# A change to a kernel

A Trainium2 kernel in raw Bass. Each change is traced through the code before it is run; then its result is given, and at the end why.

## The inputs

From the reference program:

~~~python
D_MODEL = 1024
BATCH = 1
SEQ = 1024
DEPTH = 2
N_MIXERS = 2
EPS = 1e-6
A_HEADS = 16
A_KV_HEADS = 4
A_HEAD_DIM = D_MODEL // A_HEADS
A_WIDTH = A_HEADS * A_HEAD_DIM
A_KV_WIDTH = A_KV_HEADS * A_HEAD_DIM
WINDOW = 128
BLOCK = WINDOW
A_IN = 2 * A_WIDTH + 2 * A_KV_WIDTH
B_HEADS = 8
B_HEAD_K = 128
B_HEAD_V = 128
B_KW = B_HEADS * B_HEAD_K
B_VW = B_HEADS * B_HEAD_V
CONV_WIDTH = 5
CHUNK = 64
B_IN = 2 * B_KW + 2 * B_VW + 4 * B_HEADS
kernel_name = "hybrid_swa_sink_alibi_gated_deltanet_bidir"
_drawn_inputs = setup_inputs
def setup_inputs(seed: int = 0) -> dict:
    key = jax.random.key(seed)
    ks = jax.random.split(key, 16)
    f32 = jnp.float32
    nrm = lambda k, shape, scale: jax.random.normal(k, shape, f32) * scale
    dt = jnp.exp(jax.random.uniform(ks[10], (2, B_HEADS), f32, np.log(1e-3), np.log(1e-1)))
    return {
        "x": jax.random.normal(ks[0], (BATCH, SEQ, D_MODEL), f32),
        "attn_norm": 1.0 + nrm(ks[1], (D_MODEL,), 0.02),
        "attn_w_in": nrm(ks[2], (D_MODEL, A_IN), D_MODEL ** -0.5),
        "attn_sink": nrm(ks[3], (A_HEADS,), 0.5),
        "attn_w_out": nrm(ks[4], (A_WIDTH, D_MODEL), A_WIDTH ** -0.5),
        "delta_norm": 1.0 + nrm(ks[5], (D_MODEL,), 0.02),
        "delta_w_in": nrm(ks[6], (D_MODEL, B_IN), D_MODEL ** -0.5),
        "delta_conv": nrm(ks[7], (CONV_WIDTH, 2 * B_KW + B_VW), CONV_WIDTH ** -0.5),
        "delta_a_log": jnp.log(jax.random.uniform(ks[8], (2, B_HEADS), f32, 1.0, 16.0)),
        "delta_dt_bias": dt + jnp.log(-jnp.expm1(-dt)),
        "delta_out_norm": 1.0 + nrm(ks[9], (B_HEAD_V,), 0.02),
        "delta_w_out": nrm(ks[11], (B_VW, D_MODEL), B_VW ** -0.5),
        "final_norm": 1.0 + nrm(ks[12], (D_MODEL,), 0.02),
    }
def setup_inputs(seed=0):
    import zlib
    import numpy as np
    out = dict(_drawn_inputs(seed))
    spreads = {}
    factors = {'attn_norm': 8.0,
     'attn_sink': 5.942,
     'delta_norm': 23.98,
     'delta_out_norm': 40.32,
     'final_norm': 8.338}
    for name, (base, spread) in spreads.items():
        noise = np.random.default_rng([zlib.crc32(name.encode()), seed]).standard_normal(out[name].shape)
        drawn = base * np.exp(spread * noise) if base else spread * noise
        out[name] = __import__('jax').numpy.asarray(drawn.astype(out[name].dtype))
    for name, factor in factors.items():
        out[name] = (out[name] * factor).astype(out[name].dtype)
    return out
~~~

## The kernel

This version passes the check below. Parts that the changes do not touch are left out, as marked.

~~~python
import concourse.bass as bass
from concourse import mybir
from contextlib import ExitStack
F32 = mybir.dt.float32
F32R = mybir.dt.float32r
I32 = mybir.dt.int32
ALU = mybir.AluOpType
ACT = mybir.ActivationFunctionType
AX = mybir.AxisListType
P = 128
SEQ, D = 1024, 1024
NT = SEQ // P
KT = D // P
HALF = 512
EPS = 1e-6
NEG = -1e30
A_HEADS, A_GROUPS, DH = 16, 4, 64
HPG = A_HEADS // A_GROUPS
W0_TILES = 5
B_HEADS = 8
W1_TILES = 4
FIN_EARLY = 10
FIN_HEADS = 6
BLK = 16
LV0 = 4
XR = 3
def hybrid_encoder_kernel(nc, x, w0, wout0, w1, wba, wout1, norm0, norm1, normf, sink, convw, alog, dtb, onorm, out):
    ctx = ExitStack()
    with ctx:
        def sb(name, shape, dt=F32):
            return ctx.enter_context(nc.sbuf_tensor(name, shape, dt))
        def sem(name):
            return ctx.enter_context(nc.semaphore(name))
# ... lines 34 to 37 left out
        stat = sb("stat", [P, 6, NT])
# ... lines 39 to 43 left out
        ARENA = 52096
        arena_at = nc.sbuf_base
        arena = sb("arena", [P, ARENA])
        top = [0]
        def take(shape):
            n = 1
            for s in shape:
                n *= s
            a = arena[:, top[0]:top[0] + n]
            top[0] += n
            assert top[0] <= ARENA, top[0]
            names = "abcdef"[:len(shape)]
            if len(shape) == 1:
                return a
            return a.rearrange(f"p ({' '.join(names)}) -> p {' '.join(names)}",
                               **{c: s for c, s in zip(names[:-1], shape[:-1])})
        def take_rounded(name, shape):
            t = nc.alloc_sbuf_tensor_at(name, [P] + shape, F32R, offset=arena_at + 4 * top[0])
            take(shape)
            return t
        hn_hi = take_rounded("hn_hi", [KT, SEQ])
        hn_lo = take_rounded("hn_lo", [KT, SEQ])
        HN_END = top[0]
        w0_hi = take_rounded("w0_hi", [2, KT, P])
        w0_lo = take_rounded("w0_lo", [2, KT, P])
        ring0 = take([2, KT, P])
        gate_a = take([2, SEQ])
        top[0] = HN_END
        wout = take([KT, D])
        WOUT_END = top[0]
        kz_b = take([SEQ])
        vtok_b = take([NT, DH])
        gate_b = take([2, SEQ])
        bias = take([HPG, 3 * P])
        pr_at = top[0]
        pr = take([2 * HPG, 3 * P])
        pT = take([3, HALF])
        wba_s = pT[:, 0, 0:KT * 32].rearrange("p (k e) -> p k e", e=32)
        oT = take([KT, SEQ])
        kz_a, kvT = oT[:, KT - 2], oT[:, KT - 1]
        xr = take([XR, D])
        qT = take([2, 2, SEQ])
        xn_of = (qT[:, 1], qT[:, 0])
# ... lines 87 to 90 left out
        sinkb = take([A_HEADS])
        distm = take([3 * P])
        disti = pr[:, 0, :].bitcast(I32)
        spare_at = top[0]
        spare = take([3 * 4 * P])
        vtok_a = spare[:, 0:NT * DH].rearrange("p (c m) -> p c m", c=NT)
        kz, vtok, gateT0 = (kz_a, kz_b), (vtok_a, vtok_b), (gate_a, gate_b)
        hn_half0 = nc.alloc_sbuf_tensor_at("hn_half", [P, 4, 4, P], F32, offset=arena_at + 4 * (pr_at + 2 * 3 * P))
        hn_half1 = nc.alloc_sbuf_tensor_at("hn_half1", [P, 3, 4, P], F32, offset=arena_at + 4 * spare_at)
        assert 2 * 3 * P + 4 * HALF <= 2 * HPG * 3 * P
        def hn_half(q):
            return hn_half0[:, q % 4] if q < 2 * NT else hn_half1[:, q % 3]
        top[0] = HN_END
        q_c = take([SEQ])
        k_c = take([2, SEQ])
# ... lines 106 to 120 left out
        ET = take([2, NT, P])
        wn_at = top[0]
        wn = take([2, NT, P])
        S = take([2, P])
        O1 = take([NT, P])
        baT = O1.rearrange("p c k -> p (c k)")[0:32, :]
        R = take([2, P])
# ... lines 128 to 149 left out
        top[0] = 0
        wout_e = take([KT, D])
        oT_e = take([KT, SEQ])
        top[0] = L1_REST
        gfb = take([D])
        x1r = take([2, D])
        top[0] = HN_END
        ytile = take([2, D])
        ysq = take([D])
        top[0] = WOUT_END
        early_sum = take([FIN_EARLY, HALF])
        assert top[0] <= L1_REST
        bank = [ctx.enter_context(nc.psum_tensor(f"bank{i}", [P, HALF], F32)) for i in range(8)]
        x1_d = nc.dram_tensor("x1_scratch", [P, NT, D], F32).ap()
        oT_d = nc.dram_tensor("oT_scratch", [B_HEADS, P, SEQ], F32).ap()
        gc_d = nc.dram_tensor("gc_scratch", [B_HEADS, 16 * P], F32).ap()
        ld_x = [sem(f"ld_x{t}") for t in range(NT)]
# ... lines 167 to 169 left out
        w0_rounded = sem("w0_rounded")
        w0_split = sem("w0_split")
# ... lines 172 to 175 left out
        hi_done = sem("hi_done")
        st_o = sem("st_o")
        ld_oT = sem("ld_oT")
        ld_fin = [sem(f"ld_fin{i}") for i in range(FIN_HEADS // 2)]
        part_full = sem("part_full")
        part_done = sem("part_done")
        ld_wout = [sem(f"ld_wout0_{i}") for i in range(3)]
        silu0_done = sem("silu0_done")
        ld_wout1 = sem("ld_wout1")
        ld_gf = sem("ld_gf")
        ld_gc = sem("ld_gc")
        ld_x1 = [sem("ld_x1a"), sem("ld_x1b")]
        st_x1 = sem("st_x1")
# ... lines 189 to 194 left out
        xn_done = sem("xn_done")
        xT_done = sem("xT_done")
        hn_done = sem("hn_done")
        acc_full = sem("acc_full")
# ... lines 199 to 208 left out
        o_done = sem("o_done")
        op_full = sem("op_full")
        x1_half = sem("x1_half")
# ... lines 212 to 275 left out
        def above_zero(value):
            return not isinstance(value, int) or value > 0
        def bc(ap, n, axis=1):
            v = ap.unsqueeze(axis)
            shape = list(v.shape)
            shape[axis] = n
            return v.to_broadcast(shape)
        def key_tiles(n):
            return [k for k in (n - 1, n, n + 1) if 0 <= k < NT]
        def tiles_before(n):
            return sum(len(key_tiles(m)) for m in range(n))
        PT_PER_GROUP = tiles_before(NT)
        def layer0_order():
            ev = []
            put = lambda *es: ev.extend(es)
            def use(g, i, hf):
                items = [[("proj", g, i, hf, k)] for k in range(KT)]
                items[-1].append(("evict", g, i, hf))
                tile = g * W0_TILES + i + 2
                if hf == 1 and tile < A_GROUPS * W0_TILES:
                    items[-1] += [("rnd", tile), ("split", tile)]
                return items
            def vt(g, i):
                return [[("vt", g, i), ("vtc", g, i)]]
            stream = []
            def fill(n):
                for _ in range(min(n, len(stream))):
                    put(*stream.pop(0))
# ... lines 304 to 325 left out
            def group_stream(g):
                items = use(g, 3, 1) + use(g, 4, 1)
                if g < A_GROUPS - 1:
                    nxt = use(g + 1, 0, 0) + use(g + 1, 0, 1) + vt(g + 1, 0) + vt(g + 1, 1)
                    nxt += use(g + 1, 1, 0) + use(g + 1, 1, 1) + use(g + 1, 2, 0) + use(g + 1, 2, 1)
                    nxt[KT + 2].append(("kz", g + 1, 0))
                    nxt[2 * KT + 4].append(("kz", g + 1, 1))
                    items += nxt + use(g + 1, 3, 0) + use(g + 1, 4, 0)
                return items
            def op_items(t):
                orders = [(hf, j) for hf in range(2) for j in (4, 5, 6, 7, 0, 1, 2, 3)]
                if t == 0:
                    orders = [(hf, j) for j0 in (4, 0) for hf in range(2) for j in range(j0, j0 + 4)]
                items = [[("op", t, hf, j)] for hf, j in orders]
                seen = [0, 0]
                for it, (hf, j) in zip(items, orders):
                    seen[hf] += 1
                    if seen[hf] == KT:
                        it.append(("add", t, hf))
                items[-1].append(("sq", 1, t))
                if t >= 1:
                    items[4].append(("nrm", 1, t - 1))
                    items[8] += [("ntr", 1, t - 1, 0), ("nout", 1, t - 1, 0), ("nhi", 1, t - 1, 0), ("nlo", 1, t - 1, 0)]
                    items[11] += [("ntr", 1, t - 1, 1), ("nout", 1, t - 1, 1), ("nhi", 1, t - 1, 1), ("nlo", 1, t - 1, 1)]
                return items
            STEPS = A_GROUPS * NT
            put(("bias", 0), ("log", 0, 0), ("mask", 0, 0))
            for B in range(STEPS + 1):
                g, n = B // NT, B % NT
# ... lines 355 to 359 left out
                    quota, share = 8, (1, 1, 1, 1, 2)
                else:
                    quota, share = 16, (2, 2, 2, 2, 3)
                if 2 <= B - (A_GROUPS - 1) * NT < NT + 1:
                    stream += op_items(B - (A_GROUPS - 1) * NT - 2)
                before = len(stream)
                if B < STEPS:
                    put(("log", B, 1), ("mask", B, 1), ("neg", B))
# ... lines 368 to 372 left out
                        fill(share[1 + i])
                if B < STEPS:
                    put(("exp", B))
                    if n == 0:
                        put(("silu0", g, 0))
                    if n == 2:
                        put(("silu0", g, 1))
# ... lines 380 to 388 left out
                fill(quota - (before - len(stream)))
                if n == NT - 1 and g < A_GROUPS - 1:
                    assert not stream, (B, len(stream))
            stream += op_items(NT - 1)
            fill(len(stream) - 8)
            put(("w1rnd", 0), ("w1split", 0), ("w1rnd", 1), ("w1split", 1))
            fill(len(stream))
# ... lines 396 to 398 left out
            for hf in range(2):
                put(("nhi", 1, NT - 1, hf), ("nlo", 1, NT - 1, hf))
            return ev
        AEV = layer0_order()
        def rank_of(keys):
            return {k: r for r, k in enumerate(keys)}
        ACC = rank_of([e for e in AEV if e[0] == "vt" or (e[0] == "proj" and e[4] == 0)])
        TR = rank_of([e[1:] for e in AEV if e[0] == "tr"])
        OP = rank_of([e[1:3] for e in AEV if e[0] == "add"])
        LAST_PROJ = [e[1:] for e in AEV if e[0] == "evict"][-1]
        SILU0 = rank_of([e[1:] for e in AEV if e[0] == "silu0"])
        KZ = rank_of([e[1:] for e in AEV if e[0] == "kz"])
        def acc_rank(g, i, hf):
            return ACC["proj", g, i, hf, 0]
        def acc_emptied(r):
            return acc_free[r % 2], r // 2 + 1
        def s_bank(hd):
            return bank[2 + hd % 2]
        def pT_bank(r):
            return bank[4 + r % 2]
        def ntr_bank(layer, t, hf):
            if layer == 0:
                return bank[4 + 2 * (t % 2) + hf]
            return bank[4] if t == NT - 1 and hf == 1 else bank[7]
        TILES = [("K", 0), ("Q", 0), ("V", 0), ("K", 1), ("V", 1)]
# ... lines 424 to 427 left out
        NTILES = len(TILES)
        FIN_TILES = [5, 0, 1, 2, 6, 3, 4, 7]
# ... lines 430 to 432 left out
            def f(n):
                for e in stream[:n]:
                    ev.append(e)
                    if e[2:] == (1, KT - 1) and e[1] + 2 < NTILES:
                        ev.append(("ws", e[1] + 2))
                del stream[:n]
# ... lines 439 to 442 left out
            def fe(n):
                for items in early[:n]:
                    ev.extend(items)
                del early[:n]
            def put(*events):
                ev.extend(events)
            def conv(part, h, *taps):
                if h < B_HEADS:
                    ev.extend(("conv", part, h, j) for j in taps)
            def stage(what, h):
                ev.extend((what, h, rnd, p) for rnd in range(2) for p in range(2))
            def sub_pieces(h):
                return ([("sub", h, "t"), ("sub", h, "m", 0), ("sub", h, "m", 1), ("sub", h, "m", 2), ("sub", h, "m", 3)]
                        + [("sub", h, "j", j) for j in range(BLK - 1)] + [("sub", h, "r", n) for n in range(4)] + [("sub", h, "o")])
            def spread(h):
                return [("init", h, rnd, p) for rnd in range(2) for p in range(2)]
# ... lines 459 to 562 left out
        EV = layer1_order()
        def by_dve(t):
            return t % 4 == 0 and t >= 8
        def gate_of(h):
            return k_c[:, 0] if h == B_HEADS - 1 else gateT1
        def w_key(e):
            return e[:3] + (0,) if e[0] == "proj" else e
        W_BANK, W_USE, W_DONE = {}, {}, {}
# ... lines 571 to 583 left out
        def w_bank(e):
            return bank[W_BANK[w_key(e)]]
        def evicted(e):
            return W_free[W_BANK[w_key(e)]], W_USE[w_key(e)]
        conv_rank = {e[1:3]: n + 1 for n, e in enumerate([e for e in EV if e[0] == "conv" and e[3] == 4])}
        silu_rank = {e[1:3]: n + 1 for n, e in enumerate([e for e in EV if e[0] == "silu"])}
        def raw_of(part, h):
            return raw_first if (part, h) == ("K", 1) else raw[:, 1 if part == "Q" else 0]
        def raw_reader(part, h):
            return {"K": ("V", h - 1 if h > 1 else -1), "Q": ("Q", h - 1), "V": ("K", h) if h != 1 else ("V", 0)}[part]
        def conv_dst(part, h):
            return {"K": k_c[:, h % 2], "Q": q_c, "V": v_c}[part]
        def fin_bank(u):
            return bank[(2, 3, 4, 5, 0, 1)[u % 6]]
        def tri_bank(rnd, p):
            return bank[2 + 2 * rnd + p]
        def tri64(b):
            return b.rearrange("p (f c i) -> p f c i", f=2, c=4)
        def unit_group(rnd, p):
            d = p
            lo = 4 * rnd if d == 0 else 4 * (1 - rnd)
            return d, lo
        def first_o1(s):
            return s <= 3 or s == NT - 1
        def o1_act(s):
            return sum(2 for i in range(1, s + 1) if first_o1(i))
        def o1_dve(s):
            return sum(2 for i in range(1, s + 1) if not first_o1(i))
        O1_ACT, O1_DVE = o1_act(NT - 1), o1_dve(NT - 1)
        def by4(b):
            return b.rearrange("p (c k) -> p c k", k=P)
        block = ctx.enter_context(nc.Block())
        @block.sync
        def _(sp):
# ... lines 618 to 623 left out
            for t in range(XR, NT):
# ... lines 625 to 634 left out
                if t == XR + 1:
                    for i in range(2):
                        sp.wait_ge(w0_split, i + 1)
                        sp.dma_start(ring0[:, i], w0[0, 2 + i]).then_inc(ld_w[i], 16)
            for tile in range(4, A_GROUPS * W0_TILES):
                sp.wait_ge(w0_split, tile - 1)
                sp.dma_start(ring0[:, tile % 2], w0[tile // W0_TILES, tile % W0_TILES]).then_inc(ld_w[tile % 2], 16)
            sp.wait_ge(xn_done, NT)
            for t in range(XR):
                sp.dma_start(xr[:, t, :], x[:, t, :]).then_inc(ld_x[t], 16)
            sp.wait_ge(w0_split, A_GROUPS * W0_TILES)
            sp.dma_start(wout[:, 4:6], wout0[:, 4:6]).then_inc(ld_wout[0], 16)
            sp.wait_ge(o_done, (A_GROUPS - 1) * NT)
            sp.dma_start(wout[:, 6:8], wout0[:, 6:8]).then_inc(ld_wout[1], 16)
            sp.wait_ge(acc_full, acc_rank(*LAST_PROJ) + 1)
            sp.dma_start(wout[:, 0:4], wout0[:, 0:4]).then_inc(ld_wout[2], 16)
            for t in range(NT):
                if t == NT - 2:
                    for i in range(2):
                        sp.wait_ge(pv_full, A_GROUPS * NT)
                        sp.wait_ge(o_done, A_GROUPS * NT)
                        sp.dma_start(ring1[:, i], w1[0, i]).then_inc(ld_v[i], 16)
                sp.wait_ge(x1_half, 2 * t + 2)
                sp.dma_start(x1_d[:, t, :], xr[:, t % XR, :]).then_inc(st_x1, 16)
                if t + XR < NT:
                    sp.wait_ge(st_x1, 16 * (t + 1))
                    sp.wait_ge(xn_done, NT + t + 1)
                    sp.dma_start(xr[:, t % XR, :], x[:, t + XR, :]).then_inc(ld_x[t + XR], 16)
            for i in range(2):
                sp.wait_ge(w_split, i + 1)
                part, h = TILES[i + 2]
# ... lines 666 to 719 left out
        def _(pool):
# ... lines 721 to 726 left out
            gp.affine_select(out=bandm, in_=bandm, compare_op=ALU.is_ge, fill=NEG, base=0,
                             pattern=[[1, 3 * P]], channel_multiplier=-1).then_inc(pch, 1)
            pool.wait_ge(pch, 3)
            gp.affine_select(out=bandm, in_=bandm, compare_op=ALU.is_ge, fill=NEG, base=2 * P,
                             pattern=[[-1, 3 * P]], channel_multiplier=1).then_inc(consts, 1)
            gp.iota(disti, pattern=[[1, 3 * P]], base=-P, channel_multiplier=-1).then_inc(consts, 1)
            pool.wait_ge(consts, 3)
            for e in AEV:
                if e[0] == "nlo":
                    layer, t, hf = e[1:]
                    q = 2 * (NT * layer + t) + hf
                    tok, ks = slice(t * P, (t + 1) * P), slice(4 * hf, 4 * hf + 4)
                    pool.wait_ge(hi_done, q + 1)
                    gp.tensor_tensor(hn_lo[:, ks, tok], hn_half(q), hn_hi[:, ks, tok].bitcast(F32),
                                     ALU.subtract).then_inc(hn_done, 1)
                elif e[0] == "split":
                    tile = e[1]
                    pool.wait_ge(w0_rounded, tile + 1)
                    gp.tensor_tensor(w0_lo[:, tile % 2], ring0[:, tile % 2], w0_hi[:, tile % 2].bitcast(F32),
                                     ALU.subtract).then_inc(w0_split, 1)
                elif e[0] == "w1split":
                    i = e[1]
                    pool.wait_ge(w_rounded, i + 1)
                    gp.tensor_tensor(w_lo[:, i], ring1[:, i], w_hi[:, i].bitcast(F32), ALU.subtract).then_inc(w_split, 1)
            pool.wait_ge(l1_ready, 1)
            pool.wait_ge(hn_done, 4 * NT)
            for d in range(2):
                gp.memset(emask[:, d], 0.0).then_inc(pch, 1)
                gp.memset(cum[:, d], 1.0).then_inc(pch, 1)
            for j in range(2):
                gp.memset(raw[:, j, 0:2], 0.0)
                gp.memset(raw[:, j, SEQ + 2:SEQ + 4], 0.0).then_inc(consts, 1)
            gp.memset(raw_first[:, 0:2], 0.0)
            gp.memset(raw_first[:, SEQ + 2:SEQ + 4], 0.0).then_inc(consts, 1)
# ... lines 761 to 792 left out
        def _(act):
            sc = nc.scalar
            for e in AEV:
                if e[0] == "sq":
                    layer, t = e[1:]
                    n = NT * layer + t
                    if layer == 0:
                        act.wait_ge(ld_x[t], 16)
                    else:
                        act.wait_ge(x1_half, 2 * t + 2)
                    if above_zero(2 * (n - 1)):
                        act.wait_ge(xT_done, 2 * (n - 1))
                    sc.activation(xn_of[layer][:, t % 2], xr[:, t % XR], ACT.Square,
                                  accum_out=stat[:, 0, t:t + 1]).then_inc(sq_done, 1)
                    act.wait_ge(ms_done, n + 1)
                    sc.activation(stat[:, 2, t:t + 1], stat[:, 1, t:t + 1], ACT.Sqrt).then_inc(rt_done, 1)
                elif e[0] == "nhi":
                    layer, t, hf = e[1:]
                    q = 2 * (NT * layer + t) + hf
                    act.wait_ge(half_done, q + 1)
                    sc.activation(hn_hi[:, 4 * hf:4 * hf + 4, t * P:(t + 1) * P], hn_half(q), ACT.Copy).then_inc(hi_done, 1)
                elif e[0] == "rnd":
                    tile = e[1]
                    act.wait_ge(ld_w[tile % 2], 16 * (tile // 2 + 1))
                    if tile >= 2:
                        act.wait_ge(acc_full, acc_rank((tile - 2) // W0_TILES, (tile - 2) % W0_TILES, 1) + 1)
                    sc.activation(w0_hi[:, tile % 2], ring0[:, tile % 2], ACT.Copy).then_inc(w0_rounded, 1)
                elif e[0] == "evict":
                    g, i, hf = e[1:]
                    r = acc_rank(g, i, hf)
                    sl = slice(hf * HALF, (hf + 1) * HALF)
                    act.wait_ge(acc_full, r + 1)
                    if i == 0:
                        if g > 0:
# ... lines 827 to 841 left out
                elif e[0] == "exp":
                    B = e[1]
# ... lines 844 to 874 left out
            def full(e):
                act.wait_ge(W_full, W_DONE[w_key(e)])
                return w_bank(e), W_free[W_BANK[w_key(e)]]
# ... lines 878 to 1008 left out
        def _(dve):
            ve = nc.vector
            links = [0]
            def link(ins):
                links[0] += 1
                ins.then_inc(dch, 1)
                dve.wait_ge(dch, links[0])
            for h in range(A_HEADS):
                ve.memset(slopes[:, h:h + 1], -float(2.0 ** (-8.0 * (h + 1) / A_HEADS)))
            for e in AEV:
                if e[0] == "nrm":
                    layer, t = e[1:]
                    n = NT * layer + t
                    dve.wait_ge(sq_done, n + 1)
                    ve.tensor_scalar(stat[:, 1, t:t + 1], stat[:, 0, t:t + 1], 1.0 / D, EPS, ALU.mult, ALU.add).then_inc(ms_done, 1)
                    dve.wait_ge(rt_done, n + 1)
                    link(ve.reciprocal(stat[:, 2, t:t + 1], stat[:, 2, t:t + 1]))
                    ve.tensor_scalar(xn_of[layer][:, t % 2], xr[:, t % XR], stat[:, 2, t:t + 1], None, ALU.mult).then_inc(xn_done, 1)
                elif e[0] == "nout":
                    layer, t, hf = e[1:]
                    q = 2 * (NT * layer + t) + hf
                    if q == 0:
                        dve.wait_ge(ld_g0, 16)
                    dve.wait_ge(xT_done, q + 1)
                    back = 4 if layer == 0 else 3
                    if q >= back:
                        dve.wait_ge(hn_done, q - back + 1)
                    ve.tensor_tensor(hn_half(q), ntr_bank(layer, t, hf).rearrange("p (k i) -> p k i", i=P),
                                     bc((g0, g1)[layer][:, 4 * hf:4 * hf + 4], P, 2), ALU.mult).then_inc(half_done, 1)
                elif e[0] == "dist":
                    dve.wait_ge(ld_small, 16 * 7)
# ... lines 1040 to 1080 left out
                elif e[0] == "neg":
                    B = e[1]
# ... lines 1083 to 1085 left out
                elif e[0] == "norm":
                    B = e[1]
# ... lines 1088 to 1095 left out
                elif e[0] == "gate":
                    B = e[1]
                    g, m = B // NT, B % NT
                    dve.wait_ge(pv_full, B + 1)
                    if m % 4 == 0:
                        dve.wait_ge(silu0_done, SILU0[g, m // 4] + 1)
                    ve.tensor_tensor(oT[:, 2 * g:2 * g + 2, m * P:(m + 1) * P], bank[6][:, 0:2 * P].rearrange("p (j q) -> p j q", j=2),
                                     gateT0[g % 2][:, :, m * P:(m + 1) * P], ALU.mult).then_inc(o_done, 1)
                elif e[0] == "add":
                    t, hf = e[1:]
                    u = 2 * t + hf
                    sl = slice(hf * HALF, (hf + 1) * HALF)
                    dve.wait_ge(op_full, u + 1)
                    dve.wait_ge(ld_x[t], 32)
                    ve.tensor_tensor(xr[:, t % XR, sl], bank[u % 2][:], xr[:, t % XR, sl], ALU.add).then_inc(x1_half, 1)
            dve.wait_ge(hn_done, 4 * NT)
            dve.wait_ge(st_x1, 16 * NT)
            ve.memset(rq2, 0.0).then_inc(l1_ready, 1)
            iv, jv = vpp[:, 0].bitcast(I32), vpp[:, 1].bitcast(I32)
            def level_rows(d):
                link(ve.tensor_tensor(vpp[:, 6 + d], vpp[:, 4], cum[:, 1 - d], ALU.mult))
                for rows in quads:
                    link(ve.scalar_tensor_tensor(lev4[rows, d], vpp[rows, 6 + d, rows], -1.0, ident[rows, rows],
                                                 ALU.mult, ALU.subtract))
                    for rnd in range(2):
                        link(ve.tensor_copy(inE[rows, rnd, d], bc(ident[rows, rows], 4)))
# ... lines 1122 to 1144 left out
            def by_chunk(ap):
                return ap.rearrange("p (c e) -> p c e", e=16)
# ... lines 1147 to 1165 left out
            def full(e):
                dve.wait_ge(W_full, W_DONE[w_key(e)])
                return w_bank(e), W_free[W_BANK[w_key(e)]]
            def gram_rows(e, bank_of, part):
                h, g, cc = e[1:]
                c = 4 * g + cc
                for d in range(2):
                    u = 8 * d + c
                    ins = ve.scalar_tensor_tensor(wq[:, d, c, part], bank_of[:, cc * P:(cc + 1) * P], head_tab2[:, h % 2, 7, u:u + 1],
                                                  ET[:, d, c], ALU.mult, ALU.mult)
                return ins
# ... lines 1177 to 1312 left out
                    def turned(ap):
                        return ap.rearrange("p a b -> p b a")
# ... lines 1315 to 1387 left out
        def _(pe):
            te = nc.tensor
            def gate_logits(hf):
                pe.wait_ge(hn_done, 2 * NT + NT * (hf + 1))
                for k in range(KT):
                    for m, (wp, hp) in enumerate(((wba_hi, hn_hi), (wba_hi, hn_lo), (wba_lo, hn_hi))):
                        ins = te.matmul(bank[2 + hf][0:32, :], wp[:, k], hp[:, k, hf * HALF:(hf + 1) * HALF],
                                        start=(k == 0 and m == 0), stop=(k == KT - 1 and m == 2))
                ins.then_inc(ba_full, 1)
            pe.wait_ge(consts, 3)
            for e in AEV:
# ... lines 1399 to 1462 left out
                elif e[0] == "pv":
                    B = e[1]
# ... lines 1465 to 1477 left out
                                            start=(i == 0), stop=(i == len(kt) - 1))
                    ins.then_inc(pv_full, 1)
                elif e[0] == "op":
                    t, hf, j = e[1:]
                    u = 2 * t + hf
                    b = bank[u % 2]
                    if j == 4:
                        if u < 2:
                            pe.wait_ge(*acc_emptied(len(ACC) - 2 + u))
                        else:
                            pe.wait_ge(x1_half, u - 1)
                    if u == 0 and j in (0, 4, 6):
                        pe.wait_ge(ld_wout[{4: 0, 6: 1, 0: 2}[j]], 16)
                    if j == 6:
                        pe.wait_ge(o_done, (A_GROUPS - 1) * NT + t + 1)
                    ins = te.matmul(b[:], oT[:, j, t * P:(t + 1) * P], wout[:, j, hf * HALF:(hf + 1) * HALF],
                                    start=(j == 4), stop=(j == 3))
                    if j == 3:
                        ins.then_inc(op_full, 1)
                elif e[0] == "gl":
                    gate_logits(e[1])
            def work(e):
                sem_free, uses = evicted(e)
                if uses > 1:
                    pe.wait_ge(sem_free, uses - 1)
                return w_bank(e)
# ... lines 1504 to 1726 left out
def kernel(**inputs):
# ... lines 1728 to 1731 left out
    def tiles(w, starts):
        w3 = w.reshape(KT, P, -1)
        return np.stack([np.concatenate([w3[:, :, a:b] for a, b in cols], axis=2).transpose(1, 0, 2) for cols in starts])
    AW, KW = A_HEADS * DH, A_GROUPS * DH
# ... lines 1736 to 1740 left out
    BW = B_HEADS * P
# ... lines 1742 to 1762 left out
    for name, a in arrays.items():
        sent["in_" + name] = np.ascontiguousarray(a)
        args.append(nc.dram_tensor("in_" + name, a.shape, F32, kind="ExternalInput").ap())
    args.append(nc.dram_tensor("out", (SEQ, D), F32, kind="ExternalOutput").ap())
# ... lines 1767 to 1770 left out
~~~

## The check

Each version is built for the chip and then run in the instruction-level simulator with its race detector on. The run must end, and the outputs must be finite and agree with the reference within bounds. A version can fail by a data race, a semaphore race, a deadlock, NaN or inf, wrong values, a read of memory that it has not written, or a refusal by the build. The simulator fills memory that was never written with NaN and refuses most reads of bytes that still belong to an earlier tile. The race detector takes semaphore waits and drains, with what follows from them, as order. Queue order serves between TensorE's matmuls and transposes, except in the row-tile case below; on another engine it does not order a compute instruction's write after an earlier compute instruction's read, whatever the distance. It also counts as data races, when nothing orders them, two engines on one PSUM bank and 32-partition quadrant, reads included; two matmuls from different row tiles of one tiling mode into one bank and quadrant; and two Pool instructions in which different Q7 cores both read or both write the same 16 partitions, the cores being counted from each operand's start partition. A wait on an engine's compute instruction covers its earlier compute instructions. Most reads of SBUF or PSUM bytes last written under another tensor's name are refused, padding included.

## Change 1, to the kernel above

~~~diff
--- before.py
+++ after.py
@@ -64,21 +64,25 @@
         hn_hi = take_rounded("hn_hi", [KT, SEQ])
         hn_lo = take_rounded("hn_lo", [KT, SEQ])
         HN_END = top[0]
+        hn_f = nc.alloc_sbuf_tensor_at("hn_plain", [P, KT, SEQ], F32, offset=arena_at + 4 * KT * SEQ)
         w0_hi = take_rounded("w0_hi", [2, KT, P])
         w0_lo = take_rounded("w0_lo", [2, KT, P])
+        ring_at = top[0]
         ring0 = take([2, KT, P])
         gate_a = take([2, SEQ])
-        top[0] = HN_END
-        wout = take([KT, D])
         WOUT_END = top[0]
+        assert WOUT_END == HN_END + KT * D
+        wout_late = nc.alloc_sbuf_tensor_at("wout_late", [P, 4, D], F32, offset=arena_at + 4 * ring_at)
+        wout_late_lo = nc.alloc_sbuf_tensor_at("wout_late_lo", [P, 4, D], F32R, offset=arena_at + 4 * ring_at)
         kz_b = take([SEQ])
         vtok_b = take([NT, DH])
         gate_b = take([2, SEQ])
         bias = take([HPG, 3 * P])
-        pr_at = top[0]
         pr = take([2 * HPG, 3 * P])
         pT = take([3, HALF])
         wba_s = pT[:, 0, 0:KT * 32].rearrange("p (k e) -> p k e", e=32)
+        oT_lo = nc.alloc_sbuf_tensor_at("oT_lo", [P, KT, SEQ], F32R, offset=arena_at + 4 * top[0])
+        oT_plain = nc.alloc_sbuf_tensor_at("oT_plain", [P, KT, SEQ], F32, offset=arena_at + 4 * top[0])
         oT = take([KT, SEQ])
         kz_a, kvT = oT[:, KT - 2], oT[:, KT - 1]
         xr = take([XR, D])
@@ -91,15 +95,12 @@
         sinkb = take([A_HEADS])
         distm = take([3 * P])
         disti = pr[:, 0, :].bitcast(I32)
-        spare_at = top[0]
+        oT_hi = nc.alloc_sbuf_tensor_at("oT_hi", [P, 3, 4, P], F32R, offset=arena_at + 4 * top[0])
         spare = take([3 * 4 * P])
         vtok_a = spare[:, 0:NT * DH].rearrange("p (c m) -> p c m", c=NT)
         kz, vtok, gateT0 = (kz_a, kz_b), (vtok_a, vtok_b), (gate_a, gate_b)
-        hn_half0 = nc.alloc_sbuf_tensor_at("hn_half", [P, 4, 4, P], F32, offset=arena_at + 4 * (pr_at + 2 * 3 * P))
-        hn_half1 = nc.alloc_sbuf_tensor_at("hn_half1", [P, 3, 4, P], F32, offset=arena_at + 4 * spare_at)
-        assert 2 * 3 * P + 4 * HALF <= 2 * HPG * 3 * P
-        def hn_half(q):
-            return hn_half0[:, q % 4] if q < 2 * NT else hn_half1[:, q % 3]
+        def hn_part(t, hf):
+            return hn_f[:, 4 * hf:4 * hf + 4, t * P:(t + 1) * P]
         top[0] = HN_END
         q_c = take([SEQ])
         k_c = take([2, SEQ])
@@ -179,7 +180,9 @@
         ld_fin = [sem(f"ld_fin{i}") for i in range(FIN_HEADS // 2)]
         part_full = sem("part_full")
         part_done = sem("part_done")
-        ld_wout = [sem(f"ld_wout0_{i}") for i in range(3)]
+        ld_wout = [sem(f"ld_wout0_{i}") for i in range(4)]
+        oT_rounded = sem("oT_rounded")
+        oT_split = sem("oT_split")
         silu0_done = sem("silu0_done")
         ld_wout1 = sem("ld_wout1")
         ld_gf = sem("ld_gf")
@@ -332,22 +335,28 @@
                     nxt[2 * KT + 4].append(("kz", g + 1, 1))
                     items += nxt + use(g + 1, 3, 0) + use(g + 1, 4, 0)
                 return items
-            def op_items(t):
-                orders = [(hf, j) for hf in range(2) for j in (4, 5, 6, 7, 0, 1, 2, 3)]
-                if t == 0:
-                    orders = [(hf, j) for j0 in (4, 0) for hf in range(2) for j in range(j0, j0 + 4)]
-                items = [[("op", t, hf, j)] for hf, j in orders]
-                seen = [0, 0]
-                for it, (hf, j) in zip(items, orders):
-                    seen[hf] += 1
-                    if seen[hf] == KT:
-                        it.append(("add", t, hf))
-                items[-1].append(("sq", 1, t))
-                if t >= 1:
-                    items[4].append(("nrm", 1, t - 1))
-                    items[8] += [("ntr", 1, t - 1, 0), ("nout", 1, t - 1, 0), ("nhi", 1, t - 1, 0), ("nlo", 1, t - 1, 0)]
-                    items[11] += [("ntr", 1, t - 1, 1), ("nout", 1, t - 1, 1), ("nhi", 1, t - 1, 1), ("nlo", 1, t - 1, 1)]
+            def op_items(part, t):
+                items = [[("op", part, t, hf, j)] for hf in range(2) for j in range(4 * part, 4 * part + 4)]
+                for hf in range(2):
+                    items[4 * hf + 3].append(("add", part, t, hf))
+                if part == 0:
+                    after = OP_SEQ.index((0, t)) + 2
+                    if after < NT:
+                        items[-1] += [("ornd", after), ("osplit", after)]
+                else:
+                    items[-1].append(("sq", 1, t))
+                    if t >= 1:
+                        items[3].append(("nrm", 1, t - 1))
+                        items[5] += [("ntr", 1, t - 1, 0), ("nout", 1, t - 1, 0), ("nhi", 1, t - 1, 0), ("nlo", 1, t - 1, 0)]
+                        items[7] += [("ntr", 1, t - 1, 1), ("nout", 1, t - 1, 1), ("nhi", 1, t - 1, 1), ("nlo", 1, t - 1, 1)]
                 return items
+            def late_op(t):
+                split = [("ornd", NT + t), ("osplit", NT + t)]
+                if stream:
+                    stream[max(0, len(stream) - 8)] += split
+                else:
+                    put(*split)
+                stream.extend(op_items(1, t))
             STEPS = A_GROUPS * NT
             put(("bias", 0), ("log", 0, 0), ("mask", 0, 0))
             for B in range(STEPS + 1):
@@ -360,8 +369,14 @@
                     quota, share = 8, (1, 1, 1, 1, 2)
                 else:
                     quota, share = 16, (2, 2, 2, 2, 3)
-                if 2 <= B - (A_GROUPS - 1) * NT < NT + 1:
-                    stream += op_items(B - (A_GROUPS - 1) * NT - 2)
+                late = B - (A_GROUPS - 1) * NT
+                if late == 1:
+                    put(*[(what, i) for i in range(2) for what in ("ornd", "osplit")])
+                if late == 2:
+                    for part, t in OP_SEQ[:NT]:
+                        stream.extend(op_items(part, t))
+                if 2 <= late < NT + 1:
+                    late_op(late - 2)
                 before = len(stream)
                 if B < STEPS:
                     put(("log", B, 1), ("mask", B, 1), ("neg", B))
@@ -373,6 +388,9 @@
                         fill(share[1 + i])
                 if B < STEPS:
                     put(("exp", B))
+                    if late in (0, 1, 3, 4):
+                        for j in {0: (0, 1), 1: (2, 3), 3: (4, 5), 4: (6, 7)}[late]:
+                            put(("wornd", j), ("wosplit", j))
                     if n == 0:
                         put(("silu0", g, 0))
                     if n == 2:
@@ -389,7 +407,7 @@
                 fill(quota - (before - len(stream)))
                 if n == NT - 1 and g < A_GROUPS - 1:
                     assert not stream, (B, len(stream))
-            stream += op_items(NT - 1)
+            late_op(NT - 1)
             fill(len(stream) - 8)
             put(("w1rnd", 0), ("w1split", 0), ("w1rnd", 1), ("w1split", 1))
             fill(len(stream))
@@ -399,12 +417,35 @@
             for hf in range(2):
                 put(("nhi", 1, NT - 1, hf), ("nlo", 1, NT - 1, hf))
             return ev
+        OP_SEQ = [(0, t) for t in (3, 4, 5, 6, 7, 0, 1, 2)] + [(1, t) for t in range(NT)]
+        def xr_of(layer, t):
+            if layer == 0:
+                return xr[:, t % XR]
+            return xr[:, (OP_SEQ.index((0, t)) if t < XR else NT + t - XR) % XR]
+        def xr_early(t):
+            return xr[:, OP_SEQ.index((0, t)) % XR]
+        def wout_rows(j, hf):
+            if j < 4:
+                return hn_hi[:, 2 * j + hf, 0:HALF], hn_lo[:, 2 * j + hf, 0:HALF]
+            hi = (w0_hi, w0_lo)[(j - 4) // 2][:, j % 2].rearrange("p k i -> p (k i)")
+            return hi[:, hf * HALF:(hf + 1) * HALF], wout_late_lo[:, j - 4, hf * HALF:(hf + 1) * HALF]
+        def wout_loaded(j):
+            if j < 4:
+                return hn_f[:, 2 * j:2 * j + 2, 0:HALF]
+            return wout_late[:, j - 4].rearrange("p (f n) -> p f n", f=2)
+        def wout_hi(j):
+            if j < 4:
+                return hn_hi[:, 2 * j:2 * j + 2, 0:HALF]
+            return (w0_hi, w0_lo)[(j - 4) // 2][:, j % 2].rearrange("p (f k) i -> p f (k i)", f=2)
+        def wout_lo(j):
+            if j < 4:
+                return hn_lo[:, 2 * j:2 * j + 2, 0:HALF]
+            return wout_late_lo[:, j - 4].rearrange("p (f n) -> p f n", f=2)
         AEV = layer0_order()
         def rank_of(keys):
             return {k: r for r, k in enumerate(keys)}
         ACC = rank_of([e for e in AEV if e[0] == "vt" or (e[0] == "proj" and e[4] == 0)])
         TR = rank_of([e[1:] for e in AEV if e[0] == "tr"])
-        OP = rank_of([e[1:3] for e in AEV if e[0] == "add"])
         LAST_PROJ = [e[1:] for e in AEV if e[0] == "evict"][-1]
         SILU0 = rank_of([e[1:] for e in AEV if e[0] == "silu0"])
         KZ = rank_of([e[1:] for e in AEV if e[0] == "kz"])
@@ -640,26 +681,35 @@
                 sp.wait_ge(w0_split, tile - 1)
                 sp.dma_start(ring0[:, tile % 2], w0[tile // W0_TILES, tile % W0_TILES]).then_inc(ld_w[tile % 2], 16)
             sp.wait_ge(xn_done, NT)
-            for t in range(XR):
-                sp.dma_start(xr[:, t, :], x[:, t, :]).then_inc(ld_x[t], 16)
+            for part, t in OP_SEQ[:XR]:
+                sp.dma_start(xr_early(t), x[:, t, :]).then_inc(ld_x[t], 16)
+            sp.wait_ge(acc_full, acc_rank(A_GROUPS - 1, W0_TILES - 1, 0) + 1)
+            for i in range(2):
+                sp.dma_start(hn_f[:, 4 * i:4 * i + 4, 0:HALF],
+                             wout0[:, 2 * i:2 * i + 2].rearrange("p j (f n) -> p (j f) n", f=2)).then_inc(ld_wout[i], 16)
             sp.wait_ge(w0_split, A_GROUPS * W0_TILES)
-            sp.dma_start(wout[:, 4:6], wout0[:, 4:6]).then_inc(ld_wout[0], 16)
             sp.wait_ge(o_done, (A_GROUPS - 1) * NT)
-            sp.dma_start(wout[:, 6:8], wout0[:, 6:8]).then_inc(ld_wout[1], 16)
-            sp.wait_ge(acc_full, acc_rank(*LAST_PROJ) + 1)
-            sp.dma_start(wout[:, 0:4], wout0[:, 0:4]).then_inc(ld_wout[2], 16)
+            for i in range(2, 4):
+                sp.dma_start(wout_late[:, 2 * i - 4:2 * i - 2], wout0[:, 2 * i:2 * i + 2]).then_inc(ld_wout[i], 16)
+            for i in range(NT - XR):
+                t = OP_SEQ[i][1]
+                sp.wait_ge(x1_half, 2 * i + 2)
+                sp.dma_start(x1_d[:, t, :], xr_early(t)).then_inc(st_x1, 16)
+                sp.wait_ge(st_x1, 16 * (i + 1))
+                nxt = OP_SEQ[i + XR][1]
+                sp.dma_start(xr_early(nxt), x[:, nxt, :]).then_inc(ld_x[nxt], 16)
             for t in range(NT):
                 if t == NT - 2:
                     for i in range(2):
                         sp.wait_ge(pv_full, A_GROUPS * NT)
                         sp.wait_ge(o_done, A_GROUPS * NT)
                         sp.dma_start(ring1[:, i], w1[0, i]).then_inc(ld_v[i], 16)
-                sp.wait_ge(x1_half, 2 * t + 2)
-                sp.dma_start(x1_d[:, t, :], xr[:, t % XR, :]).then_inc(st_x1, 16)
+                sp.wait_ge(x1_half, 2 * (NT + t) + 2)
+                sp.dma_start(x1_d[:, t, :], xr_of(1, t)).then_inc(st_x1, 16)
                 if t + XR < NT:
-                    sp.wait_ge(st_x1, 16 * (t + 1))
+                    sp.wait_ge(st_x1, 16 * (NT - XR + t + 1))
                     sp.wait_ge(xn_done, NT + t + 1)
-                    sp.dma_start(xr[:, t % XR, :], x[:, t + XR, :]).then_inc(ld_x[t + XR], 16)
+                    sp.dma_start(xr_of(1, t + XR), x1_d[:, t + XR, :]).then_inc(ld_x[t + XR], 16)
             for i in range(2):
                 sp.wait_ge(w_split, i + 1)
                 part, h = TILES[i + 2]
@@ -737,13 +787,24 @@
                     q = 2 * (NT * layer + t) + hf
                     tok, ks = slice(t * P, (t + 1) * P), slice(4 * hf, 4 * hf + 4)
                     pool.wait_ge(hi_done, q + 1)
-                    gp.tensor_tensor(hn_lo[:, ks, tok], hn_half(q), hn_hi[:, ks, tok].bitcast(F32),
+                    gp.tensor_tensor(hn_lo[:, ks, tok], hn_part(t, hf), hn_hi[:, ks, tok].bitcast(F32),
                                      ALU.subtract).then_inc(hn_done, 1)
                 elif e[0] == "split":
                     tile = e[1]
                     pool.wait_ge(w0_rounded, tile + 1)
                     gp.tensor_tensor(w0_lo[:, tile % 2], ring0[:, tile % 2], w0_hi[:, tile % 2].bitcast(F32),
                                      ALU.subtract).then_inc(w0_split, 1)
+                elif e[0] == "wosplit":
+                    j = e[1]
+                    pool.wait_ge(w0_rounded, A_GROUPS * W0_TILES + j + 1)
+                    gp.tensor_tensor(wout_lo(j), wout_loaded(j), wout_hi(j).bitcast(F32), ALU.subtract).then_inc(w0_split, 1)
+                elif e[0] == "osplit":
+                    i = e[1]
+                    part, t = OP_SEQ[i]
+                    js, tok = slice(4 * part, 4 * part + 4), slice(t * P, (t + 1) * P)
+                    pool.wait_ge(oT_rounded, i + 1)
+                    gp.tensor_tensor(oT_lo[:, js, tok], oT_plain[:, js, tok], oT_hi[:, i % 3].bitcast(F32),
+                                     ALU.subtract).then_inc(oT_split, 1)
                 elif e[0] == "w1split":
                     i = e[1]
                     pool.wait_ge(w_rounded, i + 1)
@@ -799,18 +860,34 @@
                     if layer == 0:
                         act.wait_ge(ld_x[t], 16)
                     else:
-                        act.wait_ge(x1_half, 2 * t + 2)
+                        act.wait_ge(x1_half, 2 * (NT + t) + 2)
                     if above_zero(2 * (n - 1)):
                         act.wait_ge(xT_done, 2 * (n - 1))
-                    sc.activation(xn_of[layer][:, t % 2], xr[:, t % XR], ACT.Square,
+                    sc.activation(xn_of[layer][:, t % 2], xr_of(layer, t), ACT.Square,
                                   accum_out=stat[:, 0, t:t + 1]).then_inc(sq_done, 1)
+                elif e[0] == "nrm":
+                    layer, t = e[1:]
+                    n = NT * layer + t
                     act.wait_ge(ms_done, n + 1)
                     sc.activation(stat[:, 2, t:t + 1], stat[:, 1, t:t + 1], ACT.Sqrt).then_inc(rt_done, 1)
                 elif e[0] == "nhi":
                     layer, t, hf = e[1:]
                     q = 2 * (NT * layer + t) + hf
                     act.wait_ge(half_done, q + 1)
-                    sc.activation(hn_hi[:, 4 * hf:4 * hf + 4, t * P:(t + 1) * P], hn_half(q), ACT.Copy).then_inc(hi_done, 1)
+                    sc.activation(hn_hi[:, 4 * hf:4 * hf + 4, t * P:(t + 1) * P], hn_part(t, hf), ACT.Copy).then_inc(hi_done, 1)
+                elif e[0] == "wornd":
+                    j = e[1]
+                    act.wait_ge(ld_wout[j // 2], 16)
+                    if j >= 4:
+                        act.wait_ge(acc_full, acc_rank(*LAST_PROJ) + 1)
+                    sc.activation(wout_hi(j), wout_loaded(j), ACT.Copy).then_inc(w0_rounded, 1)
+                elif e[0] == "ornd":
+                    i = e[1]
+                    part, t = OP_SEQ[i]
+                    act.wait_ge(o_done, (A_GROUPS - 1) * NT + (t + 1 if part else 0))
+                    if i >= 3:
+                        act.wait_ge(op_full, 2 * (i - 3) + 2)
+                    sc.activation(oT_hi[:, i % 3], oT[:, 4 * part:4 * part + 4, t * P:(t + 1) * P], ACT.Copy).then_inc(oT_rounded, 1)
                 elif e[0] == "rnd":
                     tile = e[1]
                     act.wait_ge(ld_w[tile % 2], 16 * (tile // 2 + 1))
@@ -1023,17 +1100,14 @@
                     ve.tensor_scalar(stat[:, 1, t:t + 1], stat[:, 0, t:t + 1], 1.0 / D, EPS, ALU.mult, ALU.add).then_inc(ms_done, 1)
                     dve.wait_ge(rt_done, n + 1)
                     link(ve.reciprocal(stat[:, 2, t:t + 1], stat[:, 2, t:t + 1]))
-                    ve.tensor_scalar(xn_of[layer][:, t % 2], xr[:, t % XR], stat[:, 2, t:t + 1], None, ALU.mult).then_inc(xn_done, 1)
+                    ve.tensor_scalar(xn_of[layer][:, t % 2], xr_of(layer, t), stat[:, 2, t:t + 1], None, ALU.mult).then_inc(xn_done, 1)
                 elif e[0] == "nout":
                     layer, t, hf = e[1:]
                     q = 2 * (NT * layer + t) + hf
                     if q == 0:
                         dve.wait_ge(ld_g0, 16)
                     dve.wait_ge(xT_done, q + 1)
-                    back = 4 if layer == 0 else 3
-                    if q >= back:
-                        dve.wait_ge(hn_done, q - back + 1)
-                    ve.tensor_tensor(hn_half(q), ntr_bank(layer, t, hf).rearrange("p (k i) -> p k i", i=P),
+                    ve.tensor_tensor(hn_part(t, hf), ntr_bank(layer, t, hf).rearrange("p (k i) -> p k i", i=P),
                                      bc((g0, g1)[layer][:, 4 * hf:4 * hf + 4], P, 2), ALU.mult).then_inc(half_done, 1)
                 elif e[0] == "dist":
                     dve.wait_ge(ld_small, 16 * 7)
@@ -1102,14 +1176,15 @@
                     ve.tensor_tensor(oT[:, 2 * g:2 * g + 2, m * P:(m + 1) * P], bank[6][:, 0:2 * P].rearrange("p (j q) -> p j q", j=2),
                                      gateT0[g % 2][:, :, m * P:(m + 1) * P], ALU.mult).then_inc(o_done, 1)
                 elif e[0] == "add":
-                    t, hf = e[1:]
-                    u = 2 * t + hf
+                    part, t, hf = e[1:]
+                    u = 2 * OP_SEQ.index((part, t)) + hf
                     sl = slice(hf * HALF, (hf + 1) * HALF)
+                    row = (xr_of(1, t) if part else xr_early(t))[:, sl]
                     dve.wait_ge(op_full, u + 1)
-                    dve.wait_ge(ld_x[t], 32)
-                    ve.tensor_tensor(xr[:, t % XR, sl], bank[u % 2][:], xr[:, t % XR, sl], ALU.add).then_inc(x1_half, 1)
+                    dve.wait_ge(ld_x[t], 48 if part and t >= XR else 32)
+                    ve.tensor_tensor(row, bank[u % 2][:], row, ALU.add).then_inc(x1_half, 1)
             dve.wait_ge(hn_done, 4 * NT)
-            dve.wait_ge(st_x1, 16 * NT)
+            dve.wait_ge(st_x1, 16 * (2 * NT - XR))
             ve.memset(rq2, 0.0).then_inc(l1_ready, 1)
             iv, jv = vpp[:, 0].bitcast(I32), vpp[:, 1].bitcast(I32)
             def level_rows(d):
@@ -1478,21 +1553,24 @@
                                             start=(i == 0), stop=(i == len(kt) - 1))
                     ins.then_inc(pv_full, 1)
                 elif e[0] == "op":
-                    t, hf, j = e[1:]
-                    u = 2 * t + hf
-                    b = bank[u % 2]
-                    if j == 4:
+                    part, t, hf, j = e[1:]
+                    i = OP_SEQ.index((part, t))
+                    u = 2 * i + hf
+                    if j == 4 * part:
                         if u < 2:
                             pe.wait_ge(*acc_emptied(len(ACC) - 2 + u))
                         else:
                             pe.wait_ge(x1_half, u - 1)
-                    if u == 0 and j in (0, 4, 6):
-                        pe.wait_ge(ld_wout[{4: 0, 6: 1, 0: 2}[j]], 16)
-                    if j == 6:
-                        pe.wait_ge(o_done, (A_GROUPS - 1) * NT + t + 1)
-                    ins = te.matmul(b[:], oT[:, j, t * P:(t + 1) * P], wout[:, j, hf * HALF:(hf + 1) * HALF],
-                                    start=(j == 4), stop=(j == 3))
-                    if j == 3:
+                        if hf == 0:
+                            pe.wait_ge(oT_split, i + 1)
+                    if hf == 0 and i in (0, NT):
+                        pe.wait_ge(w0_split, A_GROUPS * W0_TILES + j + 1)
+                    o_lo = oT_lo[:, j, t * P:(t + 1) * P]
+                    o_hi = oT_hi[:, i % 3, j - 4 * part]
+                    w_rows_hi, w_rows_lo = wout_rows(j, hf)
+                    for m, (op, wp) in enumerate(((o_hi, w_rows_hi), (o_lo, w_rows_hi), (o_hi, w_rows_lo))):
+                        ins = te.matmul(bank[u % 2][:], op, wp, start=(j == 4 * part and m == 0), stop=(j == 4 * part + 3 and m == 2))
+                    if j == 4 * part + 3:
                         ins.then_inc(op_full, 1)
                 elif e[0] == "gl":
                     gate_logits(e[1])
~~~

### Trace

1. Hunks in order.
- Layout: `hn_f` ("hn_plain") overlays `hn_lo`. `wout_late` and `wout_late_lo` overlay `ring0` and `gate_a`. `oT_lo` and `oT_plain` overlay `oT`, and `oT_hi` overlays `spare`. `hn_half` goes.
- Semaphores: `ld_wout` grows to 4; `oT_rounded` and `oT_split` are new.
- Order: `op_items(part, t)`, `late_op`, `ornd`/`osplit` and `wornd`/`wosplit`; `OP_SEQ` and the row helpers.
- SP: `xr` traffic in two passes through `x1_d`, and new `wout0` loads.
- Pool: `nlo` in place, `wosplit`, `osplit`.
- ACT: the Sqrt moves to `nrm`; `wornd` and `ornd` are new.
- DVE: the `hn_done` wait goes from `nout`; `add` gains a part and new counts.
- PE: three matmuls per `op`, over banks 0 and 1.

2. Layout in words. `hn_hi` is 0..8192 and `hn_lo` 8192..16384. `hn_f` starts at KT*SEQ = 8192, so it lies exactly on `hn_lo`. `w0_hi` ends at 18432, `w0_lo` at 20480, `ring0` at 22528 and `gate_a` at 24576, which is HN_END + 8192, so the assert holds. `wout_late` covers 20480..24576. Removing `take` for `wout` does not move later tensors.

3. Does the removed `hn_done` wait expose `hn_part`? In layer 0 each q has its own region: t=0 hf=0 is k 0..3 of tokens 0..127, and t=7 hf=1 is k 4..7 of tokens 896..1023. DVE writes hn_plain, ACT reads hn_plain, then Pool reads hn_plain and writes hn_lo in place. In layer 1, `dve.wait_ge(xT_done, q + 1)` follows a PE transpose issued after the last projection and all part 0 matmuls, and a wait on an engine's compute instruction covers its earlier compute instructions. The old reads are thus finished.

4. Early weights. SP waits for `acc_rank(A_GROUPS - 1, W0_TILES - 1, 0) + 1` and then writes columns 0:512 of `hn_f`. `group_stream` leaves only `use(3, 3, 1)` and `use(3, 4, 1)` after that, both on tokens 512 and up. `wornd` reads hn_plain and writes `hn_hi`; `wosplit` reads hn_plain and writes hn_lo. PE reads hn_hi and hn_lo, each last written under its own name.

5. Late weights. The loads wait for `w0_split` 20 and `o_done` 24. Group 2 is the last on `gate_a`, and its eight gates bring `o_done` to 24. For j=4..7 `wornd` also waits for LAST_PROJ before writing `w0_hi` or `w0_lo`. The view is [2, 512] on both sides. Bytes loaded under wout_late are read under wout_late, then written and read as wout_late_lo, so the names agree.

6. Counts. The last `rnd` is tile 19, attached to use(3,2,1), and the stream assertion empties it before late = 0. `w0_rounded` therefore reaches 20 before `wornd` 0, which makes it 21, and `wornd` 7 makes it 28. PE waits 21..24 for op 0 and 25..28 for op 8. ACT and Pool each follow one event order, so these counts rise by rank.

7. Can `ornd` deadlock? `ornd` 0 and 1 need `o_done` 24. `ornd` 2 is attached to the end of op 0 and has i < 3. `ornd` 3 at the end of op 1 waits for `op_full` 2, which is op 0. `late_op(0)` finds 64 op items and places `ornd` 8 on the first item of op 7; it needs `op_full` 12, which is op 5. With quotas of 16, `ornd` 15 falls on the first item of op 14 and needs op 12. Slot i%3 is free each time. The quota branch and the place of `gate` in the order are partly left out (`layer0_order`), so they are not relied on further.

8. `xr` slots. Part 0 indices 0, 1, 2 are tokens 3, 4, 5; indices 5, 6, 7 are tokens 0, 1, 2 in slots 2, 0, 1. `xr_of(1, 0)` is slot 2, matching. Token 3 returns in slot 8%3 = 2 after token 0's store and `xn_done`. Its third load makes `ld_x[3]` 48, as `add` waits. The total of stores is 5 + 8 = 13 = 2*NT - XR. The reload of `x1_d` follows a completed store. These sums are consistent.

9. `oT_hi` over `spare`: group 2 is the last user of `vtok_a`, and `o_done` 24 implies its `pv` matmuls finished, since `gate` waits for `pv_full`. ACT writes oT_hi; Pool and PE read oT_hi.

10. What name do the bytes read by `osplit` carry? The Pool line is `gp.tensor_tensor(oT_lo[:, js, tok], oT_plain[:, js, tok], oT_hi[:, i % 3].bitcast(F32), ALU.subtract)`. `oT_plain` is its own tensor, from `alloc_sbuf_tensor_at("oT_plain", ...)`. The producer is still `ve.tensor_tensor(oT[:, 2 * g:2 * g + 2, m * P:(m + 1) * P], ...)`, where `oT = take([KT, SEQ])` is a view of `arena`. No printed line writes through `oT_plain`.
For i=0, part 0, t=3: blocks 0..3 of tokens 384..511 were written by the gates of groups 0 and 1, B=3 and B=11, under arena. `ornd` 0 reads `oT`, also under arena, which is accepted. `osplit` 0 then reads the same bytes as oT_plain, though they were last written under arena. The check refuses such a read. Ordering does not help, and the values there are right.

11. Does a hidden line write `oT_plain`? The name first appears in this diff, and all the diff's uses are printed: the allocation and this one read. The left-out lines are unchanged, so they cannot name it. The contrast with `hn_part` is exact: there `nout` was changed to write under hn_plain, while `gate` was left as it was.

12. Remaining places. The Sqrt on ACT now runs at `nrm`, after the Square in the same order; DVE waits for `rt_done`. Each bank group opens with `start` at m=0 of its first j and stops at m=2 of its last. Pool operands are all SBUF and span all partitions.

13. Weighing. The ordering, counts and weight overlays close on printed lines. The read of `oT_plain` is certain on every schedule and comes at the first `osplit`, before any output projection. The forecast is a refused read of bytes belonging to another tensor.

Verdict before the run: it reads memory that it has not written, or goes out of bounds (chance of passing: 5 in 100).

### Result

The version read memory that it had not written, or went out of bounds.

~~~text
RuntimeError: Attempt to read data for sbuf tensor oT_plain_57 (id: 25) accessed memory that's potentially conflicting with
  - arena (line 31, 
~~~

## Trying a fix

Step 10 found this fault. The message, cut after "(line 31, ", refuses a read through `oT_plain_57` (id: 25), and names `arena`, which line 31 concerns, as conflicting. The Pool split must read through `oT`, the gate's name; `ornd` already does, so only this reader needs changing.

~~~diff
--- before.py
+++ after.py
@@ -83,5 +83,4 @@
         wba_s = pT[:, 0, 0:KT * 32].rearrange("p (k e) -> p k e", e=32)
         oT_lo = nc.alloc_sbuf_tensor_at("oT_lo", [P, KT, SEQ], F32R, offset=arena_at + 4 * top[0])
-        oT_plain = nc.alloc_sbuf_tensor_at("oT_plain", [P, KT, SEQ], F32, offset=arena_at + 4 * top[0])
         oT = take([KT, SEQ])
         kz_a, kvT = oT[:, KT - 2], oT[:, KT - 1]
@@ -804,5 +803,5 @@
                     js, tok = slice(4 * part, 4 * part + 4), slice(t * P, (t + 1) * P)
                     pool.wait_ge(oT_rounded, i + 1)
-                    gp.tensor_tensor(oT_lo[:, js, tok], oT_plain[:, js, tok], oT_hi[:, i % 3].bitcast(F32),
+                    gp.tensor_tensor(oT_lo[:, js, tok], oT[:, js, tok], oT_hi[:, i % 3].bitcast(F32),
                                      ALU.subtract).then_inc(oT_split, 1)
                 elif e[0] == "w1split":
~~~

Each split now reads the gate's bytes through `arena`, then writes them as `oT_lo`, the name PE reads. `ornd` reads its block before `oT_rounded` releases the split, and no block is split twice. Addresses, counts and space stay as they were. The remaining risk is a fault that the refused first split hid, such as a collision in the left-out layout or event order. The printed waits for weights, rows and `oT_hi` slots close, so a pass is likely. Chance of passing: 84 in 100.

The patched version was refused by the build.

~~~text
DOES NOT COMPILE: (TensorTensor: I-443)Source Kernel "kernel:"File "kernel.py",line 805 [INTERNAL_ERROR] [NCC_IBIR228] State buffer allocation failed: total size of tensors that need to be allocated in state buffer to execute I-443 exceeds state buffer per-partition capacity.
Total accessed bytes per partition: 247304
Tensor details:
arena: 208384 Bytes per Partition and total of: 26673152 Bytes in SB
oT_hi_57: 6144 Bytes per Partition and total of: 786432 Bytes in SB
oT_lo_56: 32768 Bytes per Partition and total of: 4194304 Bytes in SB
SB partition size: 229376
[cut]
~~~

### A second try, on top of the first

The first cause was right about the names, but its patch fell short: the build stops before any run. I-443 accesses `arena` at 208384 bytes per partition, `oT_hi_57` at 6144 and `oT_lo_56` at 32768. These sum to 247296; the message totals 247304, above its SB size of 229376. Whole tensors are counted, and overlaps count again. That is the split after it was made to read `oT` through `arena`. A plain name must return for it, and the producer must use that name. A whole plain tensor at the gate would give 208384 + 32768 = 241152, also too much, since `gateT0` is in `arena`. Two plain halves of 4 * 1024 * 4 = 16384 bytes give 224768. Each gate and each split stays within one half. The gate, `ornd` and `osplit` must all use them.

~~~diff
--- before.py
+++ after.py
@@ -83,4 +83,6 @@
         wba_s = pT[:, 0, 0:KT * 32].rearrange("p (k e) -> p k e", e=32)
         oT_lo = nc.alloc_sbuf_tensor_at("oT_lo", [P, KT, SEQ], F32R, offset=arena_at + 4 * top[0])
+        oT_plain = [nc.alloc_sbuf_tensor_at(f"oT_plain{i}", [P, 4, SEQ], F32, offset=arena_at + 4 * (top[0] + 4 * i * SEQ))
+                    for i in range(2)]
         oT = take([KT, SEQ])
         kz_a, kvT = oT[:, KT - 2], oT[:, KT - 1]
@@ -803,5 +805,5 @@
                     js, tok = slice(4 * part, 4 * part + 4), slice(t * P, (t + 1) * P)
                     pool.wait_ge(oT_rounded, i + 1)
-                    gp.tensor_tensor(oT_lo[:, js, tok], oT[:, js, tok], oT_hi[:, i % 3].bitcast(F32),
+                    gp.tensor_tensor(oT_lo[:, js, tok], oT_plain[part][:, :, tok], oT_hi[:, i % 3].bitcast(F32),
                                      ALU.subtract).then_inc(oT_split, 1)
                 elif e[0] == "w1split":
@@ -887,5 +889,5 @@
                     if i >= 3:
                         act.wait_ge(op_full, 2 * (i - 3) + 2)
-                    sc.activation(oT_hi[:, i % 3], oT[:, 4 * part:4 * part + 4, t * P:(t + 1) * P], ACT.Copy).then_inc(oT_rounded, 1)
+                    sc.activation(oT_hi[:, i % 3], oT_plain[part][:, :, t * P:(t + 1) * P], ACT.Copy).then_inc(oT_rounded, 1)
                 elif e[0] == "rnd":
                     tile = e[1]
@@ -1173,5 +1175,5 @@
                     if m % 4 == 0:
                         dve.wait_ge(silu0_done, SILU0[g, m // 4] + 1)
-                    ve.tensor_tensor(oT[:, 2 * g:2 * g + 2, m * P:(m + 1) * P], bank[6][:, 0:2 * P].rearrange("p (j q) -> p j q", j=2),
+                    ve.tensor_tensor(oT_plain[g // 2][:, 2 * (g % 2):2 * (g % 2) + 2, m * P:(m + 1) * P], bank[6][:, 0:2 * P].rearrange("p (j q) -> p j q", j=2),
                                      gateT0[g % 2][:, :, m * P:(m + 1) * P], ALU.mult).then_inc(o_done, 1)
                 elif e[0] == "add":
~~~

Groups 0 and 1 fill half 0, groups 2 and 3 half 1, at the same addresses as before. `ornd` and `osplit` read the gate's name, and PE reads `oT_lo`. The gate totals 224768 bytes of 229376; the split totals 16384 + 32768 + 6144 = 55296. The order is unchanged. The risk is a left-out reader of `oT` through `arena`, or another fault that the build refusal hid; neither appears in printed lines. Chance of passing: 84 in 100.

The patched version passed the check.

The pass confirms the shared name and the halves for the check; it was not run on a chip. The patch only quiets the check: addresses, values and waits stay, and no overlap or part of the change is given up. The first try's "The Pool split must read through `oT`" and "so only this reader needs changing" proved false: the passing split reads a half, and that patch also changes the gate and `ornd`. That no left-out line reads the gate's output through `arena` rests on the pass, since those lines are not printed. "A plain name must return for it" is too strong: reads through `oT`, with `oT_lo` halved and `oT_hi` cut into slots, total 208384 + 16384 + 2048 = 226816, though this was not run.

## Why change 1 failed

The deciding rule comes from the check's text: most reads of bytes last written under another tensor's name are refused. Before the change, `gate` wrote and PE read under the same name, `oT`.

The build adds a second rule, shown by its refusal: the whole tensors that one instruction accesses are summed per partition, overlays counted again, and the sum must fit the partition. A large view such as `arena` leaves little room for overlaid names.

By the code the refused read was ordered: `ornd` waits for `o_done` 24 in part 0 and 24 + t + 1 in part 1, and `osplit` waits for `oT_rounded` i+1. Only the check objects to that read.

The trace in hindsight. Steps 10 and 11 decided it and hold: one followed the read back to its writer, the other closed the chance of a hidden writer. The trace did not weigh the build's per-instruction size limit, which the first try then met. Recounted: `wout_late` 20480 to 24576, `w0_rounded` 21 to 28, `op_full` 12 for `ornd` 8 and 26 for `ornd` 15, and 5 + 8 = 13 stores all agree. Step 7's "With quotas of 16" rests on a partly left-out branch. The patched version keeps the same event order, `xr` traffic and weight overlays, so its pass settles those doubts for the check; it says nothing of the chip.

To carry over. When a change adds a second tensor name over existing bytes, list every writer and reader of those bytes: for most reads, the last write before the read must use the reader's name, even where order and values are right. Then add up the whole tensors that each instruction accesses, overlays included, against the partition size.
